# Issue order of the transposed-activation loads at the start of each pass, in a hybrid GLA / sliding-window layer kernel

A Trainium2 kernel in raw Bass for eight cores, reviewed for correctness before it was run.

## The reference

~~~python
import math
import jax, jax.numpy as jnp
from jax import lax
import numpy as np
D_MODEL = 2048
BATCH = 4
SEQ = 4096
DEPTH = 1
D_MIX = D_MODEL
D_GLA = D_MIX // 2
D_SWA = D_MIX - D_GLA
GLA_HEADS = 4
GLA_DK = D_GLA // 2 // GLA_HEADS
GLA_DV = D_GLA // GLA_HEADS
GLA_KW = GLA_HEADS * GLA_DK
GATE_RANK = 16
GATE_TAU = 16.0
GLA_CHUNK = 64
SWA_HEAD_DIM = 64
SWA_Q_HEADS = D_SWA // SWA_HEAD_DIM
SWA_KV_HEADS = 2
SWA_GROUP = SWA_Q_HEADS // SWA_KV_HEADS
SWA_KVW = SWA_KV_HEADS * SWA_HEAD_DIM
WINDOW = 128
D_FF = 4 * D_MODEL
SPLITS = (GLA_KW, GLA_KW, D_GLA, D_GLA, GATE_RANK, D_SWA, SWA_KVW, SWA_KVW)
D_IN = sum(SPLITS)
ALPHA = (2 * DEPTH) ** 0.25
BETA = (8 * DEPTH) ** -0.25
LN_EPS = 1e-5
RMS_EPS = 1e-5
kernel_name = "hybrid_gla_swa_sink_deepnorm"
def split_points():
    pts, acc = [], 0
    for s in SPLITS[:-1]:
        acc += s
        pts.append(acc)
    return pts
def layer_norm(x, g, b):
    xf = x.astype(jnp.float32)
    mu = jnp.mean(xf, axis=-1, keepdims=True)
    var = jnp.mean(jnp.square(xf - mu), axis=-1, keepdims=True)
    y = (xf - mu) * lax.rsqrt(var + LN_EPS) * g.astype(jnp.float32) + b.astype(jnp.float32)
    return y.astype(x.dtype)
def gla_mixer(q, k, v, gk, g_out, norm_w):
    B, S, H, dk = q.shape
    dv = v.shape[-1]
    C = GLA_CHUNK
    nc = S // C
    def to_chunks(t):
        return t.astype(jnp.float32).reshape(B, nc, C, H, t.shape[-1]).transpose(1, 0, 3, 2, 4)
    qc = to_chunks(q) * (dk ** -0.5)
    kc, vc, gc = to_chunks(k), to_chunks(v), to_chunks(gk)
    bc = jnp.cumsum(gc, axis=3)
    causal = jnp.tril(jnp.ones((C, C), dtype=bool))
    def step(state, inp):
        qb, kb, vb, bb = inp
        o_inter = jnp.einsum('bhcd,bhde->bhce', qb * jnp.exp(bb), state)
        diff = bb[:, :, :, None, :] - bb[:, :, None, :, :]
        decay = jnp.exp(jnp.where(causal[:, :, None], diff, -jnp.inf))
        attn = jnp.einsum('bhijd,bhjd->bhij', qb[:, :, :, None, :] * decay, kb)
        o_intra = jnp.einsum('bhij,bhje->bhie', attn, vb)
        b_last = bb[:, :, -1:, :]
        k_dec = kb * jnp.exp(b_last - bb)
        new_state = state * jnp.exp(b_last[:, :, 0, :, None]) + jnp.einsum('bhcd,bhce->bhde', k_dec, vb)
        return new_state, o_inter + o_intra
    state0 = jnp.zeros((B, H, dk, dv), jnp.float32)
    _, oc = lax.scan(step, state0, (qc, kc, vc, bc))
    o = oc.transpose(1, 0, 3, 2, 4).reshape(B, S, H, dv)
    o = o * lax.rsqrt(jnp.mean(jnp.square(o), axis=-1, keepdims=True) + RMS_EPS)
    o = o * norm_w.astype(jnp.float32) * jax.nn.silu(g_out.astype(jnp.float32))
    return o.reshape(B, S, H * dv).astype(q.dtype)
def swa_mixer(q, k, v, sinks):
    B, S, _, dh = q.shape
    W = WINDOW
    nb = S // W
    qb = q.astype(jnp.float32).reshape(B, nb, W, SWA_KV_HEADS, SWA_GROUP, dh)
    def band(t):
        tb = t.astype(jnp.float32).reshape(B, nb, W, SWA_KV_HEADS, dh)
        prev = jnp.concatenate([jnp.zeros_like(tb[:, :1]), tb[:, :-1]], axis=1)
        return jnp.concatenate([prev, tb], axis=2)
    kb, vb = band(k), band(v)
    s = jnp.einsum('bnqhgd,bnkhd->bnhgqk', qb, kb) * (dh ** -0.5)
    qi = jnp.arange(W)[:, None]
    kj = jnp.arange(2 * W)[None, :]
    in_window = (kj > qi) & (kj <= qi + W)
    blk = jnp.arange(nb)[:, None, None]
    valid = in_window[None] & ((blk > 0) | (kj[None] >= W))
    s = jnp.where(valid[None, :, None, None], s, -jnp.inf)
    sink = sinks.astype(jnp.float32).reshape(SWA_KV_HEADS, SWA_GROUP)[None, None, :, :, None, None]
    m = jnp.maximum(jnp.max(s, axis=-1, keepdims=True), sink)
    p = jnp.exp(s - m)
    denom = jnp.sum(p, axis=-1, keepdims=True) + jnp.exp(sink - m)
    o = jnp.einsum('bnhgqk,bnkhd->bnqhgd', p / denom, vb)
    return o.reshape(B, S, SWA_Q_HEADS * dh).astype(q.dtype)
def setup_inputs(seed: int = 0) -> dict:
    key = jax.random.key(seed)
    ks = jax.random.split(key, 12)
    f32 = jnp.float32
    x = jax.random.normal(ks[0], (BATCH, SEQ, D_MODEL), f32)
    col_scale = np.concatenate([np.full((s,), BETA if i in (2, 6, 7) else 1.0, np.float32)
                                for i, s in enumerate(SPLITS)])
    w_in = jax.random.normal(ks[1], (DEPTH, D_MODEL, D_IN), f32) * (D_MODEL ** -0.5) * jnp.asarray(col_scale)
    w_gk2 = jax.random.normal(ks[2], (DEPTH, GATE_RANK, GLA_KW), f32) * (GATE_RANK ** -0.5)
    b_gk = 0.1 * jax.random.normal(ks[3], (DEPTH, GLA_KW), f32)
    gla_norm_w = 1.0 + 0.02 * jax.random.normal(ks[4], (DEPTH, GLA_DV), f32)
    swa_sinks = 0.5 * jax.random.normal(ks[5], (DEPTH, SWA_Q_HEADS), f32)
    w_out = jax.random.normal(ks[6], (DEPTH, D_MIX, D_MODEL), f32) * (D_MIX ** -0.5) * BETA
    ln1_g = 1.0 + 0.02 * jax.random.normal(ks[7], (DEPTH, D_MODEL), f32)
    ln1_b = 0.02 * jax.random.normal(ks[8], (DEPTH, D_MODEL), f32)
    w_up = jax.random.normal(ks[9], (DEPTH, D_MODEL, D_FF), f32) * (D_MODEL ** -0.5)
    w_down = jax.random.normal(ks[10], (DEPTH, D_FF, D_MODEL), f32) * (D_FF ** -0.5) * BETA
    k2 = jax.random.split(ks[11], 2)
    ln2_g = 1.0 + 0.02 * jax.random.normal(k2[0], (DEPTH, D_MODEL), f32)
    ln2_b = 0.02 * jax.random.normal(k2[1], (DEPTH, D_MODEL), f32)
    return {"x": x, "w_in": w_in, "w_gk2": w_gk2, "b_gk": b_gk, "gla_norm_w": gla_norm_w,
            "swa_sinks": swa_sinks, "w_out": w_out, "ln1_g": ln1_g, "ln1_b": ln1_b,
            "w_up": w_up, "w_down": w_down, "ln2_g": ln2_g, "ln2_b": ln2_b}
def reference(x, w_in, w_gk2, b_gk, gla_norm_w, swa_sinks, w_out, ln1_g, ln1_b,
              w_up, w_down, ln2_g, ln2_b):
    B, S, _ = x.shape
    pts = split_points()
    for l in range(DEPTH):
        proj = jnp.einsum('bsd,de->bse', x, w_in[l])
        q_g, k_g, v_g, g_g, gk_lo, q_s, k_s, v_s = jnp.split(proj, pts, axis=-1)
        gk = jax.nn.log_sigmoid((jnp.einsum('bsr,rk->bsk', gk_lo, w_gk2[l]) + b_gk[l]).astype(jnp.float32)) / GATE_TAU
        gla_out = gla_mixer(q_g.reshape(B, S, GLA_HEADS, GLA_DK),
                            k_g.reshape(B, S, GLA_HEADS, GLA_DK),
                            v_g.reshape(B, S, GLA_HEADS, GLA_DV),
                            gk.reshape(B, S, GLA_HEADS, GLA_DK),
                            g_g.reshape(B, S, GLA_HEADS, GLA_DV),
                            gla_norm_w[l])
        swa_out = swa_mixer(q_s.reshape(B, S, SWA_Q_HEADS, SWA_HEAD_DIM),
                            k_s.reshape(B, S, SWA_KV_HEADS, SWA_HEAD_DIM),
                            v_s.reshape(B, S, SWA_KV_HEADS, SWA_HEAD_DIM),
                            swa_sinks[l])
        mix = jnp.einsum('bse,ed->bsd', jnp.concatenate([gla_out, swa_out], axis=-1), w_out[l])
        x = layer_norm(ALPHA * x + mix, ln1_g[l], ln1_b[l])
        hdn = jnp.square(jax.nn.relu(jnp.einsum('bsd,df->bsf', x, w_up[l])))
        ff = jnp.einsum('bsf,fd->bsd', hdn, w_down[l])
        x = layer_norm(ALPHA * x + ff, ln2_g[l], ln2_b[l])
    return x
~~~

## The kernel before

This version read memory that it had not written, or went out of bounds:

~~~text
RuntimeError: Attempt to read data for sbuf tensor xreg0 (id: 7) accessed memory that's uninitialized
~~~

~~~python
import contextlib
import numpy as np
import concourse.bass as bass
import concourse.mybir as mybir
from concourse.bass_utils import run_bass_kernel_spmd
F32 = mybir.dt.float32
BF16 = mybir.dt.bfloat16
AF = mybir.ActivationFunctionType
ALU = mybir.AluOpType
D = 2048
NTOK = 2048
NT = 1024
DFF = 8192
ALPHA = 2.0 ** 0.25
LN_EPS = 1e-5
RMS_EPS = 1e-5
WIN_COLS = 400 + 4 * 768 + 1024
RING = 16384
ENGS = ["pe", "act", "dve", "pool", "sp"]
class Tile:
    __slots__ = ("name", "w", "r")
    def __init__(self, name):
        self.name = name
        self.w = None
        self.r = {}
class Op:
    __slots__ = ("eng", "idx", "fn", "waits", "signal", "stream", "sval")
GRAIN = {"small": 4, "bnst": 96, "negcC": 32, "eC": 32}
class Prog:
    def __init__(self):
        self.ops = {e: [] for e in ENGS}
        self.waited = {e: {} for e in ENGS}
        self.streams = {}
        self.tiles = {}
        self.cache = {}
    def t(self, *key):
        tl = self.tiles.get(key)
        if tl is None:
            tl = Tile(key)
            self.tiles[key] = tl
        return tl
    def pieces(self, ap):
        if isinstance(ap, Tile):
            return [ap]
        name = ap.tensor.name
        if name.startswith("ps"):
            return [self.t(name)]
        dims = tuple((int(s), int(n)) for s, n in ap.ap)
        esz = mybir.dt.size(ap.dtype)
        key = (name, int(ap.offset), dims, esz)
        got = self.cache.get(key)
        if got is not None:
            return got
        grain = GRAIN.get(name, 512)
        off = int(ap.offset) % dims[0][0]
        free = [(s, n) for s, n in dims[1:] if n > 1 and s != 0]
        inner = (1, 1)
        if free:
            inner = free[-1]
            free = free[:-1]
        starts = [off]
        for s, n in free:
            starts = [b + s * i for b in starts for i in range(n)]
        span = (inner[1] - 1) * inner[0] + 1
        ids = set()
        for b in starts:
            ids.update(range(b * esz // grain, ((b + span) * esz - 1) // grain + 1))
        got = [self.t(name, i) for i in sorted(ids)]
        self.cache[key] = got
        return got
    def add(self, eng, fn, reads=(), writes=(), stream=None):
        op = Op()
        op.eng = eng
        op.fn = fn
        op.idx = len(self.ops[eng])
        op.signal = False
        op.stream = stream
        op.sval = None
        rt = [tl for ap in reads for tl in self.pieces(ap)]
        wt = [tl for ap in writes for tl in self.pieces(ap)]
        if stream is not None:
            self.streams[stream] = self.streams.get(stream, 0) + 1
            op.sval = 16 * self.streams[stream]
            wt.append(self.t("stream", stream))
        deps = []
        for tl in rt:
            if tl.w is not None:
                deps.append(tl.w)
        for tl in wt:
            if tl.w is not None:
                deps.append(tl.w)
            deps.extend(tl.r.values())
        best = {}
        for d in deps:
            if d.stream is not None:
                key = ("s", d.stream)
                val = d.sval
            else:
                if d.eng == eng and eng == "pe":
                    continue
                key = ("e", d.eng)
                val = d.idx
            if key not in best or val > best[key][0]:
                best[key] = (val, d)
        waits = []
        wd = self.waited[eng]
        for key, (val, d) in best.items():
            if val <= wd.get(key, -1):
                continue
            wd[key] = val
            waits.append(d)
            if d.stream is None:
                d.signal = True
        op.waits = waits
        rkey = ("s", stream) if stream is not None else ("e", eng)
        for tl in rt:
            tl.r[rkey] = op
        for tl in wt:
            tl.w = op
            tl.r = {}
        self.ops[eng].append(op)
        return op
    def emit(self, block, sems_eng, sems_stream):
        for e in ENGS:
            cnt = 0
            for op in self.ops[e]:
                if op.stream is None and op.signal:
                    cnt += 1
                    op.sval = cnt
        def run(h, e):
            for op in self.ops[e]:
                for d in op.waits:
                    sem = sems_stream[d.stream] if d.stream is not None else sems_eng[d.eng]
                    h.wait_ge(sem, d.sval)
                ins = op.fn(h)
                if op.stream is not None:
                    ins.then_inc(sems_stream[op.stream], 16)
                elif op.signal:
                    ins.then_inc(sems_eng[e], 1)
        block.tensor(lambda h: run(h, "pe"))
        block.scalar(lambda h: run(h, "act"))
        block.vector(lambda h: run(h, "dve"))
        block.gpsimd(lambda h: run(h, "pool"))
        block.sync(lambda h: run(h, "sp"))
def chain(*gens):
    for g in gens:
        yield from g
def advance(g):
    try:
        next(g)
        return True
    except StopIteration:
        return False
def drive(main, *lights):
    debt = [0.0 for _ in lights]
    while advance(main):
        for i, (g, rate) in enumerate(lights):
            debt[i] += rate
            while debt[i] >= 1.0:
                debt[i] -= 1.0
                if not advance(g):
                    debt[i] = -1e9
def build_program():
    nc = bass.Bass("TRN2", target_bir_lowering=False)
    def din(name, shape):
        return nc.dram_tensor(name, shape, F32, kind="ExternalInput").ap()
    x_own = din("x_own", [NTOK, D])
    xT_own = din("xT_own", [D, NTOK])
    xT_prev = din("xT_prev", [D, NTOK])
    w_in = din("w_in", [D, WIN_COLS])
    w_gk2 = din("w_gk2", [16, 512])
    b_gk = din("b_gk", [128, 4])
    normw = din("normw", [1, 256])
    sinks = din("sinks", [128, 8])
    w_out = din("w_out", [D, D])
    lnrow = din("lnrow", [4, D])
    w_up = din("w_up", [D, DFF])
    w_down = din("w_down", [DFF, D])
    masks = din("masks", [128, 4 * 128])
    scanpat = din("scanpat", [128, 512])
    ident_in = din("ident", [128, 128])
    y = nc.dram_tensor("y", [NTOK, D], F32, kind="ExternalOutput").ap()
    w_in_v = w_in.rearrange("(kc p) n -> p kc n", p=128)
    w_out_v = w_out.rearrange("(kc p) n -> p kc n", p=128)
    w_up_v = w_up.rearrange("(kc p) n -> p kc n", p=128)
    w_down_v = w_down.rearrange("(fc p) n -> p fc n", p=128)
    xT_own_v = xT_own.rearrange("(kc p) t -> p kc t", p=128)
    xT_prev_v = xT_prev.rearrange("(kc p) t -> p kc t", p=128)
    es = contextlib.ExitStack()
    with es:
        def sb(name, shape, dtype):
            return es.enter_context(nc.sbuf_tensor(name, shape, dtype))
        WR = sb("wring", [128, RING], BF16)
        XR = [sb(f"xreg{i}", [128, 16384], BF16) for i in range(2)]
        RA = sb("racc", [128, 32768], BF16)
        EX = sb("rext", [128, 8192], BF16)
        EY = sb("rexu", [128, 4096], BF16)
        ident_b = sb("ident_b", [128, 128], BF16)
        ones_b = sb("ones_b", [128, 64], BF16)
        masks_b = sb("masks_b", [128, 4, 128], BF16)
        pat_f = sb("pat_f", [128, 512], F32)
        wgk2_b = sb("wgk2_b", [16, 512], BF16)
        negb = sb("negb", [128, 4], F32)
        normw_bc = sb("normw_bc", [128, 256], F32)
        sinkexp = sb("sinkexp", [128, 8], F32)
        ksT = sb("ksT", [128, 2, 1152], BF16)
        vs = sb("vs", [128, 9, 128], BF16)
        tmpr_t = sb("tmpr", [128, 2, 512], F32)
        S_f = sb("S_f", [128, 4, 256], F32)
        S_b = sb("S_b", [128, 4, 256], BF16)
        negcC = sb("negcC", [128, 4, 8], F32)
        eC = sb("eC", [128, 4, 8], F32)
        small = sb("small", [128, 64], F32)
        bnst = sb("bnst", [128, 8, 4, 6], F32)
        ps = [es.enter_context(nc.psum_tensor(f"ps{i}", [128, 512], F32)) for i in range(8)]
        sems_eng = {e: es.enter_context(nc.semaphore(f"sem_{e}")) for e in ENGS}
        sems_stream = {}
        def f32v(reg, off, n):
            return reg[:, off:off + 2 * n].bitcast(F32)
        c_f = f32v(RA, 0, 4096).rearrange("p (h t) -> p h t", h=4)
        tmpf = [f32v(RA, 8192 + i * 1024, 512) for i in range(4)]
        ktT = [RA[:, 12288 + i * 1024: 12288 + (i + 1) * 1024] for i in range(2)]
        qtT = [RA[:, 14336 + i * 1024: 14336 + (i + 1) * 1024] for i in range(2)]
        kd_tok = [RA[:, 16384 + i * 1024: 16384 + (i + 1) * 1024].rearrange("p (t d) -> p t d", d=128) for i in range(2)]
        v_tok = RA[:, 18432:20480].rearrange("p (t e) -> p t e", e=256)
        gw = f32v(RA, 20480, 2048).rearrange("p (t e) -> p t e", e=256)
        qsT = [RA[:, 24576 + i * 4096: 24576 + (i + 1) * 4096].rearrange("p (c t) -> p c t", c=4) for i in range(2)]
        PT = [EX[:, i * 512:(i + 1) * 512] for i in range(8)]
        swtmp = [f32v(EX, 4096 + i * 1024, 512) for i in range(2)]
        kdT = [EX[:, 6144 + i * 512: 6144 + (i + 1) * 512] for i in range(2)]
        At4 = [EX[:, 7168 + i * 512: 7168 + (i + 1) * 512] for i in range(2)]
        gla_h = [EY[:, i * 2048:(i + 1) * 2048].rearrange("p (t e) -> p t e", e=256) for i in range(2)]
        gkloT = EY[0:16, 0:1024]
        junk = tmpr_t[:, 0, 0:128].bitcast(BF16)
        tmpr = [tmpr_t[:, i, :] for i in range(2)]
        x1b = [EY[:, i * 2048:(i + 1) * 2048] for i in range(2)]
        gbc = f32v(EX, 0, 2048)
        bbc = f32v(EX, 4096, 2048)
        XV = [XR[i][:, :].rearrange("p (k t) -> p k t", k=16) for i in range(2)]
        acc = [f32v(RA, t * 4096, 2048) for t in range(8)]
        def record(P, wplan):
            T = P.t
            wlog = []
            bank_ctr = [0]
            def next_bank():
                i = bank_ctr[0] % 8
                bank_ctr[0] += 1
                return ps[i]
            small_ctr = [0]
            def next_small(n=1):
                if n > 1 and small_ctr[0] % n:
                    small_ctr[0] += n - small_ctr[0] % n
                i = small_ctr[0] % 64
                small_ctr[0] += n
                return small[:, i:i + n]
            def mm(out, lhsT, rhs, start, stop):
                P.add("pe", lambda h: h.matmul(out, lhsT=lhsT, rhs=rhs, start=start, stop=stop), [lhsT, rhs], [out])
            def tr(out, in_):
                P.add("pe", lambda h: h.transpose(out, in_, ident_b[:]), [in_, ident_b[:]], [out])
            def act(out, in_, func, bias=None, scale=None, accum_out=None):
                kw = {}
                rd = [in_]
                wr = [out]
                if bias is not None:
                    kw["bias"] = bias
                    if not isinstance(bias, float):
                        rd.append(bias)
                if scale is not None:
                    kw["scale"] = scale
                    if not isinstance(scale, float):
                        rd.append(scale)
                if accum_out is not None:
                    kw["accum_out"] = accum_out
                    wr.append(accum_out)
                P.add("act", lambda h: h.activation(out, in_, func, **kw), rd, wr)
            def tt(out, in0, in1, op):
                P.add("dve", lambda h: h.tensor_tensor(out, in0, in1, op), [in0, in1], [out])
            def ts(out, in0, s1, s2, op0, op1):
                rd = [in0] + [s for s in (s1, s2) if s is not None and not isinstance(s, float)]
                P.add("dve", lambda h: h.tensor_scalar(out, in0, s1, s2, op0, op1), rd, [out])
            def stt(out, in0, scalar, in1, op0, op1):
                rd = [in0, in1] + ([] if isinstance(scalar, float) else [scalar])
                P.add("dve", lambda h: h.scalar_tensor_tensor(out, in0, scalar, in1, op0, op1), rd, [out])
            def cp(eng, out, in_):
                if eng == "act":
                    P.add("act", lambda h: h.copy(out, in_), [in_], [out])
                else:
                    P.add(eng, lambda h: h.tensor_copy(out, in_), [in_], [out])
            def memset(out, v):
                P.add("dve", lambda h: h.memset(out, v), [], [out])
            def dma(q, stream, out, in_, reads, writes):
                P.add(q, lambda h: h.dma_start(out=out, in_=in_), reads, writes, stream=stream)
            walloc = []
            wrel = set()
            wissued = [0]
            def alloc_w(j):
                while len(walloc) <= j:
                    _, nk, ncols = wplan[len(walloc)]
                    n = nk * ncols
                    lo = walloc[-1][1] if walloc else 0
                    if n == RING // 2:
                        lo = -(-lo // n) * n
                    if lo + n > RING:
                        lo = 0
                    walloc.append((lo, lo + n))
                return walloc[j]
            def w_view(lo, nk, ncols):
                return WR[:, lo:lo + nk * ncols].rearrange("p (k n) -> p k n", n=ncols)
            def issue_w():
                while wissued[0] < len(wplan):
                    j = wissued[0]
                    lo, hi = alloc_w(j)
                    if any(i not in wrel and walloc[i][0] < hi and lo < walloc[i][1] for i in range(max(0, j - 8), j)):
                        break
                    src_ap, nk, ncols = wplan[j]
                    out = w_view(lo, nk, ncols)
                    dma("pool", f"w{j % 6}", out, src_ap, [], [out])
                    wissued[0] += 1
            def load_w(src_ap, nk, ncols):
                i = len(wlog)
                wlog.append((src_ap, nk, ncols))
                if wplan is None:
                    return i, w_view(0, nk, ncols)
                issue_w()
                assert wissued[0] > i
                return i, w_view(alloc_w(i)[0], nk, ncols)
            def release_w(i):
                if wplan is not None:
                    wrel.add(i)
                    issue_w()
            xq = []
            def queue_xT(src_v, pi, reg):
                for half in range(2):
                    for kg in range(4):
                        c0 = pi * NT + half * 512
                        out = XV[reg][:, kg * 4:(kg + 1) * 4, half * 512:(half + 1) * 512]
                        xq.append((f"x{half * 4 + kg}", out, src_v[:, kg * 4:(kg + 1) * 4, c0:c0 + 512]))
            def issue_x(n):
                for _ in range(min(n, len(xq))):
                    s, out, in_ = xq.pop(0)
                    dma("pool", s, out, in_, [], [out])
            queue_xT(xT_prev_v, 0, 0)
            issue_x(4)
            dma("pool", "c0", wgk2_b[:], w_gk2, [], [wgk2_b[:]])
            dma("pool", "c1", ident_b[:], ident_in, [], [ident_b[:]])
            dma("sp", "c2", negb[:], b_gk, [], [negb[:]])
            dma("sp", "c3", pat_f[:], scanpat, [], [pat_f[:]])
            dma("sp", "c4", normw_bc[:], normw.partition_broadcast(128), [], [normw_bc[:]])
            dma("sp", "c5", sinkexp[:], sinks, [], [sinkexp[:]])
            memset(S_f[:], 0.0)
            memset(S_b[:], 0.0)
            memset(ones_b[:], 1.0)
            memset(ksT[:], 0.0)
            memset(vs[:], 0.0)
            ts(negb[:], negb[:], -1.0, None, ALU.mult, ALU.bypass)
            def do_pass(p):
                full = p >= 2
                pi = p % 2
                first_own = p == 2
                tok0 = pi * NT
                xT = XV[p % 2]
                mixT = XV[(p + 1) % 2]
                def proj_fm(wv, c0, m, half, bk):
                    for kc in range(16):
                        mm(bk[0:m, :], wv[:, kc, c0:c0 + m], xT[:, kc, half * 512:(half + 1) * 512], kc == 0, kc == 15)
                def proj_tm(wv, c0, n, t, out_ap):
                    for kc in range(16):
                        mm(out_ap, xT[:, kc, t * 128:(t + 1) * 128], wv[:, kc, c0:c0 + n], kc == 0, kc == 15)
                def misc():
                    wi, wv = load_w(w_in_v[:, :, 0:400], 16, 400)
                    for half in range(2):
                        bk = next_bank()
                        proj_fm(wv, 384, 16, half, bk)
                        cp("act", gkloT[:, half * 512:(half + 1) * 512], bk[0:16, :])
                        yield
                        if full:
                            for g in range(2):
                                bk = next_bank()
                                proj_fm(wv, g * 128, 128, half, bk)
                                cp("act", ksT[:, g, 128 + half * 512: 128 + (half + 1) * 512], bk[:, :])
                                yield
                        elif pi == 1 and half == 1:
                            for g in range(2):
                                bk = next_bank()
                                for kc in range(16):
                                    mm(bk[:, 0:128], wv[:, kc, g * 128:(g + 1) * 128], xT[:, kc, 896:1024], kc == 0, kc == 15)
                                cp("act", ksT[:, g, 1024:1152], bk[:, 0:128])
                            bk = next_bank()
                            proj_tm(wv, 256, 128, 7, bk[:, 0:128])
                            cp("act", vs[:, 8, :], bk[:, 0:128])
                            yield
                        for h in range(4):
                            bk = next_bank()
                            mm(bk[:, :], wgk2_b[:, h * 128:(h + 1) * 128], gkloT[:, half * 512:(half + 1) * 512], True, True)
                            tf = tmpf[(h * 2 + half) % 4]
                            act(tf, bk[:, :], AF.Exp, bias=negb[:, h:h + 1], scale=-1.0)
                            act(tf, tf, AF.Ln, bias=1.0)
                            P.add("dve", lambda hh, o=c_f[:, h, half * 512:(half + 1) * 512], d0=pat_f[:, :], d1=tf:
                                  hh.tensor_tensor_scan(o, d0, d1, 0.0, ALU.mult, ALU.add), [pat_f[:, :], tf],
                                  [c_f[:, h, half * 512:(half + 1) * 512]])
                        if full:
                            yield
                            bk = next_bank()
                            for j in range(4):
                                proj_tm(wv, 256, 128, half * 4 + j, bk[:, j * 128:(j + 1) * 128])
                            cp("act", vs[:, 1 + half * 4: 5 + half * 4, :], bk[:, :].rearrange("p (t e) -> p t e", t=4))
                        yield
                    release_w(wi)
                    ts(negcC[:].rearrange("p h c -> p (h c)"),
                       c_f.rearrange("p h (c t) -> p (h c) t", t=128)[:, :, 127], -1.0 / 16.0, None, ALU.mult, ALU.bypass)
                    act(eC[:].rearrange("p h c -> p (h c)"), negcC[:].rearrange("p h c -> p (h c)"), AF.Exp)
                def gla_proj(h):
                    hb = h % 2
                    base = 400 + h * 768
                    def kd_transposes(half):
                        bkb = next_bank()[:, :].bitcast(BF16)
                        for j in range(4):
                            tr(bkb[:, j * 128:(j + 1) * 128], kdT[half][:, j * 128:(j + 1) * 128])
                        cp("act", kd_tok[hb][:, half * 4:(half + 1) * 4, :], bkb[:, 0:512].rearrange("p (t d) -> p t d", t=4))
                    wi, wv = load_w(w_in_v[:, :, base:base + 384], 16, 384)
                    def k_step(half):
                        bk = next_bank()
                        proj_fm(wv, 0, 128, half, bk)
                        if full:
                            tf = tmpf[half]
                            act(tf, c_f[:, h, half * 512:(half + 1) * 512], AF.Exp, scale=1.0 / 16.0)
                            tt(ktT[hb][:, half * 512:(half + 1) * 512], bk[:, :], tf, ALU.mult)
                        tf = tmpf[2 + half]
                        for j in range(4):
                            cj = half * 4 + j
                            act(tf[:, j * 128:(j + 1) * 128], c_f[:, h, cj * 128:(cj + 1) * 128], AF.Exp,
                                bias=negcC[:, h, cj:cj + 1], scale=1.0 / 16.0)
                        tt(kdT[half], bk[:, :], tf, ALU.mult)
                    def v_step(tq):
                        bk = next_bank()
                        for j in range(2):
                            proj_tm(wv, 128, 256, tq * 2 + j, bk[:, j * 256:(j + 1) * 256])
                        cp("dve" if tq % 2 else "act", v_tok[:, tq * 2:tq * 2 + 2, :], bk[:, :].rearrange("p (t e) -> p t e", t=2))
                    k_step(0)
                    yield
                    k_step(1)
                    kd_transposes(0)
                    yield
                    for tq in range(4):
                        v_step(tq)
                        if tq == 0:
                            kd_transposes(1)
                        yield
                    release_w(wi)
                    if not full:
                        return
                    wi2, wv2 = load_w(w_in_v[:, :, base + 384:base + 768], 16, 384)
                    for half in range(2):
                        bk = next_bank()
                        proj_fm(wv2, 0, 128, half, bk)
                        tf = tmpf[half]
                        act(tf, c_f[:, h, half * 512:(half + 1) * 512], AF.Exp, scale=-1.0 / 16.0)
                        stt(qtT[hb][:, half * 512:(half + 1) * 512], bk[:, :], 128.0 ** -0.5, tf, ALU.mult, ALU.mult)
                        yield
                    for tq in range(4):
                        bk = next_bank()
                        for j in range(2):
                            proj_tm(wv2, 128, 256, tq * 2 + j, bk[:, j * 256:(j + 1) * 256])
                        tf = tmpf[2 + tq % 2]
                        act(tf, bk[:, :], AF.Silu)
                        tt(gw[:, tq * 2:tq * 2 + 2, :], tf.rearrange("p (t e) -> p t e", t=2),
                           normw_bc[:].unsqueeze(1).to_broadcast([128, 2, 256]), ALU.mult)
                        if tq == 3:
                            release_w(wi2)
                        yield
                def gla_chunks(h):
                    hb = h % 2
                    def chunk(t):
                        half = t // 4
                        if full:
                            bo = next_bank()
                            mm(bo[:, 0:256], At4[half][:, (t % 4) * 128:(t % 4 + 1) * 128], v_tok[:, t, :], True, False)
                            mm(bo[:, 0:256], qtT[hb][:, t * 128:(t + 1) * 128], S_b[:, h, :], False, True)
                        bu = next_bank()
                        mm(bu[:, 0:256], kd_tok[hb][:, t, :], v_tok[:, t, :], True, True)
                        stt(S_f[:, h, :], S_f[:, h, :], eC[:, h, t:t + 1], bu[:, 0:256], ALU.mult, ALU.add)
                        if full:
                            ss = next_small()
                            act(junk, bo[:, 0:256], AF.Square, accum_out=ss)
                            cp("act", S_b[:, h, :], S_f[:, h, :])
                            ln_ = next_small()
                            act(ln_, ss, AF.Ln, bias=RMS_EPS, scale=1.0 / 256.0)
                            rs = next_small()
                            act(rs, ln_, AF.Exp, scale=-0.5)
                            stt(gla_h[hb][:, t, :], bo[:, 0:256], rs, gw[:, t, :], ALU.mult, ALU.mult)
                        elif t == 7 and pi == 1:
                            cp("act", S_b[:, h, :], S_f[:, h, :])
                    def tpose(t):
                        bkb = next_bank()[:, :].bitcast(BF16)
                        for ec in range(2):
                            tr(bkb[:, ec * 128:(ec + 1) * 128], gla_h[hb][:, t, ec * 128:(ec + 1) * 128])
                        cp("act" if t % 2 else "dve", mixT[:, 2 * h:2 * h + 2, t * 128:(t + 1) * 128],
                           bkb[:, 0:256].rearrange("p (e t) -> p e t", e=2))
                    if full:
                        for half in range(2):
                            bk = next_bank()
                            for j in range(4):
                                t = half * 4 + j
                                mm(bk[:, j * 128:(j + 1) * 128], ktT[hb][:, t * 128:(t + 1) * 128],
                                   qtT[hb][:, t * 128:(t + 1) * 128], True, True)
                            tt(At4[half].rearrange("p (c t) -> p c t", c=4), bk[:, :].rearrange("p (c t) -> p c t", c=4),
                               masks_b[:, 0, :].unsqueeze(1).to_broadcast([128, 4, 128]), ALU.mult)
                        yield
                    for t in range(8):
                        if full and t:
                            tpose(t - 1)
                        chunk(t)
                        yield
                    if full:
                        tpose(7)
                        yield
                def swa_proj(g):
                    base = 400 + 4 * 768 + g * 512
                    wi, wv = load_w(w_in_v[:, :, base:base + 512], 16, 512)
                    for half in range(2):
                        for c in range(4):
                            bk = next_bank()
                            proj_fm(wv, c * 128, 128, half, bk)
                            cp("dve" if c % 2 else "act", qsT[g][:, c, half * 512:(half + 1) * 512], bk[:, :])
                            if half == 1 and c == 3:
                                release_w(wi)
                            yield
                def swa_blocks(g):
                    def st1(b):
                        for pq in range(2):
                            for kb in range(2):
                                bk = next_bank()
                                kcol = (b + kb) * 128
                                mm(bk[:, :], ksT[pq * 64:(pq + 1) * 64, g, kcol:kcol + 128],
                                   qsT[g][pq * 64:(pq + 1) * 64, :, b * 128:(b + 1) * 128], True, True)
                                mi = 1 if kb == 1 else (3 if (first_own and b == 0) else 2)
                                pt = PT[(b % 2) * 4 + pq * 2 + kb]
                                act(pt, bk[:, :], AF.Exp, scale=0.125)
                                ptv = pt.rearrange("p (c t) -> p c t", c=4)
                                tt(ptv, ptv, masks_b[:, mi, :].unsqueeze(1).to_broadcast([128, 4, 128]), ALU.mult)
                    def st2(b):
                        bn_ = next_bank()
                        bd_ = next_bank()
                        for pq in range(2):
                            for kb in range(2):
                                mm(bn_[pq * 64:(pq + 1) * 64, :], vs[:, b + kb, g * 64:(g + 1) * 64],
                                   PT[(b % 2) * 4 + pq * 2 + kb], kb == 0, kb == 1)
                        for pq in range(2):
                            for kb in range(2):
                                mm(bd_[pq * 64:(pq + 1) * 64, :], ones_b[:, :], PT[(b % 2) * 4 + pq * 2 + kb], kb == 0, kb == 1)
                        sw = swtmp[b % 2]
                        tt(sw.rearrange("p (c t) -> p c t", c=4), bd_[:, :].rearrange("p (c t) -> p c t", c=4),
                           sinkexp[:, g * 4:(g + 1) * 4].unsqueeze(2).to_broadcast([128, 4, 128]), ALU.add)
                        act(sw, sw, AF.Ln)
                        act(sw, sw, AF.Exp, scale=-1.0)
                        tt(mixT[:, 8 + 4 * g: 12 + 4 * g, b * 128:(b + 1) * 128],
                           bn_[:, :].rearrange("p (c t) -> p c t", c=4), sw.rearrange("p (c t) -> p c t", c=4), ALU.mult)
                    st1(0)
                    yield
                    for b in range(8):
                        if b + 1 < 8:
                            st1(b + 1)
                            yield
                        st2(b)
                        yield
                def carry():
                    for g in range(2):
                        cp("dve", ksT[:, g, 0:128], ksT[:, g, 1024:1152])
                    cp("dve", vs[:, 0, :], vs[:, 8, :])
                if not full:
                    drive(misc())
                    if p == 0:
                        dma("pool", "c6", masks_b[:].rearrange("p a b -> p (a b)"), masks, [], [masks_b[:]])
                    queue_xT(xT_prev_v if p == 0 else xT_own_v, 1 - pi, (p + 1) % 2)
                    last = None
                    for h in range(4):
                        issue_x(2)
                        if last is None:
                            drive(gla_proj(h))
                        else:
                            drive(gla_proj(h), (last, 1.5))
                            drive(last)
                        last = gla_chunks(h)
                    drive(last)
                    if pi == 1:
                        carry()
                    return
                if first_own:
                    act(sinkexp[:], sinkexp[:], AF.Exp)
                swa = chain(swa_blocks(0), swa_blocks(1))
                drive(misc())
                drive(swa_proj(0))
                drive(swa_proj(1), (swa, 1.0))
                drive(gla_proj(0), (swa, 1.0))
                g0, g1, g2, g3 = [gla_chunks(h) for h in range(4)]
                drive(gla_proj(1), (swa, 0.5), (g0, 1.0))
                drive(g0)
                drive(gla_proj(2), (swa, 0.5), (g1, 1.0))
                drive(g1)
                drive(swa)
                if pi == 0:
                    carry()
                proj3 = gla_proj(3)
                for _ in range(9):
                    advance(proj3)
                    advance(g2)
                drive(proj3, (g2, 1.0), (g3, 1.0))
                drive(g2)
                def load_res(t):
                    dma("sp", f"z{t}", acc[t], x_own[tok0 + t * 128: tok0 + (t + 1) * 128, :], [], [acc[t]])
                wo = [load_w(w_out_v[:, :, q * 512:(q + 1) * 512], 16, 512) for q in range(2)]
                wov = [wo[0][1], wo[1][1]]
                for q in (2, 3):
                    out = XR[p % 2][:, (q - 2) * 8192:(q - 1) * 8192].rearrange("p (k n) -> p k n", n=512)
                    dma("pool", f"wo{q}", out, w_out_v[:, :, q * 512:(q + 1) * 512], [], [out])
                    wov.append(out)
                for t in range(4):
                    load_res(t)
                def op_unit(q, t):
                    bk = next_bank()
                    for kc in range(16):
                        mm(bk[:, :], mixT[:, kc, t * 128:(t + 1) * 128], wov[q][:, kc, :], kc == 0, kc == 15)
                    zq = acc[t][:, q * 512:(q + 1) * 512]
                    stt(zq, zq, ALPHA, bk[:, :], ALU.mult, ALU.add)
                    P.add("dve", lambda hh, o=bnst[:, t, q, :], i=zq: hh.bn_stats(o, i), [zq], [bnst[:, t, q, :]])
                def normalise(t):
                    mv = next_small(2)
                    st = bnst[:, t].rearrange("p a b -> p (a b)")
                    P.add("dve", lambda hh, o=mv, i=st: hh.bn_aggr(o, i), [st], [mv])
                    ln_ = next_small()
                    act(ln_, mv[:, 1:2], AF.Ln, bias=LN_EPS)
                    rs = next_small()
                    act(rs, ln_, AF.Exp, scale=-0.5)
                    nm = next_small()
                    stt(nm, mv[:, 0:1], -1.0, rs, ALU.mult, ALU.mult)
                    act(acc[t], acc[t], AF.Identity, bias=nm, scale=rs)
                def affine(t):
                    tt(acc[t], acc[t], gbc, ALU.mult)
                    tt(acc[t], acc[t], bbc, ALU.add)
                def load_affine(i):
                    dma("sp", "gb0", gbc, lnrow[2 * i:2 * i + 1, :].partition_broadcast(128), [], [gbc])
                    dma("sp", "gb1", bbc, lnrow[2 * i + 1:2 * i + 2, :].partition_broadcast(128), [], [bbc])
                def to_x1T(t):
                    xb = x1b[t % 2]
                    for g8 in range(2):
                        bkb = next_bank()[:, :].bitcast(BF16)
                        for j in range(8):
                            dc = g8 * 8 + j
                            tr(bkb[:, j * 128:(j + 1) * 128], xb[:, dc * 128:(dc + 1) * 128])
                        cp("act" if g8 else "dve", mixT[:, g8 * 8:(g8 + 1) * 8, t * 128:(t + 1) * 128],
                           bkb.rearrange("p (k t) -> p k t", k=8))
                def ln1(t):
                    normalise(t)
                    yield
                    affine(t)
                    act(x1b[t % 2], acc[t], AF.Copy)
                    yield
                    yield
                    to_x1T(t)
                    yield
                def ln2(t):
                    normalise(t)
                    yield
                    affine(t)
                    dma("sp", f"y{t}", y[tok0 + t * 128: tok0 + (t + 1) * 128, :], acc[t], [acc[t]], [])
                    yield
                lns = []
                def step_lns():
                    for g in list(lns):
                        if not advance(g):
                            lns.remove(g)
                for q in range(4):
                    for t in range(4):
                        op_unit(q, t)
                        if q == 0:
                            advance(g3)
                        if q == 1 and t == 0:
                            drive(g3)
                            load_affine(0)
                            for t2 in range(4, 8):
                                load_res(t2)
                        step_lns()
                        if q == 3:
                            lns.append(ln1(t))
                for q in range(2):
                    for t in range(4, 8):
                        op_unit(q, t)
                        step_lns()
                    release_w(wo[q][0])
                for t in range(4, 8):
                    for q in (2, 3):
                        op_unit(q, t)
                        step_lns()
                    lns.append(ln1(t))
                hdn = XV[p % 2]
                def up_unit(wv, fcl, fc, half):
                    bk = next_bank()
                    for kc in range(16):
                        mm(bk[:, :], wv[:, kc, fcl * 128:(fcl + 1) * 128], mixT[:, kc, half * 512:(half + 1) * 512], kc == 0, kc == 15)
                    tf = tmpr[half]
                    act(tf, bk[:, :], AF.Relu)
                    tt(hdn[:, fc, half * 512:(half + 1) * 512], tf, tf, ALU.mult)
                def up_w(s, u):
                    c0 = s * 2048 + u * 512
                    return load_w(w_up_v[:, :, c0:c0 + 512], 16, 512)
                for s in range(4):
                    u0 = 0
                    if s == 0:
                        pair = [up_w(0, 0), up_w(0, 1)]
                        for half in range(2):
                            for u in range(2):
                                for fcl in range(4):
                                    if half == 1 and lns:
                                        while lns:
                                            step_lns()
                                    up_unit(pair[u][1], fcl, u * 4 + fcl, half)
                                    step_lns()
                                if half == 1:
                                    release_w(pair[u][0])
                        u0 = 2
                    for u in range(u0, 4):
                        wi, wv = up_w(s, u)
                        for fcl in range(4):
                            for half in range(2):
                                up_unit(wv, fcl, u * 4 + fcl, half)
                        release_w(wi)
                    if s == 0:
                        load_affine(1)
                    if s == 3 and pi == 0:
                        queue_xT(xT_own_v, 1, (p + 1) % 2)
                    for q in range(4):
                        wi, wv = load_w(w_down_v[:, s * 16:(s + 1) * 16, q * 512:(q + 1) * 512], 16, 512)
                        issue_x(2)
                        for t in range(8):
                            bk = next_bank()
                            for fc in range(16):
                                mm(bk[:, :], hdn[:, fc, t * 128:(t + 1) * 128], wv[:, fc, :], fc == 0, fc == 15)
                            zq = acc[t][:, q * 512:(q + 1) * 512]
                            if s == 0:
                                stt(zq, zq, ALPHA, bk[:, :], ALU.mult, ALU.add)
                            else:
                                tt(zq, zq, bk[:, :], ALU.add)
                            if s == 3:
                                P.add("dve", lambda hh, o=bnst[:, t, q, :], i=zq: hh.bn_stats(o, i), [zq], [bnst[:, t, q, :]])
                                if q == 3:
                                    step_lns()
                                    lns.append(ln2(t))
                        release_w(wi)
                while lns:
                    step_lns()
            for p in range(4):
                do_pass(p)
            P.add("sp", lambda h: h.nop(), [T("stream", f"y{t}") for t in range(8)], [])
            return wlog
        plan = record(Prog(), None)
        P = Prog()
        record(P, plan)
        for s in P.streams:
            sems_stream[s] = es.enter_context(nc.semaphore(f"sem_{s}"))
        block = es.enter_context(nc.Block())
        P.emit(block, sems_eng, sems_stream)
    return nc
def host_layout(x, w_in, w_gk2, b_gk, gla_norm_w, swa_sinks, w_out, ln1_g, ln1_b, w_up, w_down, ln2_g, ln2_b):
    f = np.float32
    w = np.asarray(w_in[0], f)
    qg, kg, vg, gg = w[:, 0:512], w[:, 512:1024], w[:, 1024:2048], w[:, 2048:3072]
    gk = w[:, 3072:3088]
    qs, ks, vsw = w[:, 3088:4112], w[:, 4112:4240], w[:, 4240:4368]
    cols = [ks[:, 0:64], ks[:, 0:64], ks[:, 64:128], ks[:, 64:128], vsw, gk]
    for h in range(4):
        cols += [kg[:, h * 128:(h + 1) * 128], vg[:, h * 256:(h + 1) * 256], qg[:, h * 128:(h + 1) * 128], gg[:, h * 256:(h + 1) * 256]]
    cols.append(qs)
    w_in_r = np.ascontiguousarray(np.concatenate(cols, axis=1))
    assert w_in_r.shape == (D, WIN_COLS)
    sinks = np.zeros((128, 8), f)
    sk = np.asarray(swa_sinks[0], f)
    for g in range(2):
        for c in range(4):
            for p in range(2):
                sinks[p * 64:(p + 1) * 64, g * 4 + c] = sk[8 * g + 2 * c + p]
    lnrow = np.stack([np.asarray(a[0], f) for a in (ln1_g, ln1_b, ln2_g, ln2_b)])
    j = np.arange(128)[:, None]
    i = np.arange(128)[None, :]
    causal = (j <= i).astype(f)
    cur = (j <= i).astype(f)
    prev = (j > i).astype(f)
    scanpat = np.ones((128, 512), f)
    scanpat[:, ::128] = 0.0
    common = {
        "w_in": w_in_r,
        "w_gk2": np.ascontiguousarray(np.asarray(w_gk2[0], f)),
        "b_gk": np.ascontiguousarray(np.asarray(b_gk[0], f).reshape(4, 128).T),
        "normw": np.ascontiguousarray(np.asarray(gla_norm_w[0], f)[None, :]),
        "sinks": sinks,
        "w_out": np.ascontiguousarray(np.asarray(w_out[0], f)),
        "lnrow": lnrow,
        "w_up": np.ascontiguousarray(np.asarray(w_up[0], f)),
        "w_down": np.ascontiguousarray(np.asarray(w_down[0], f)),
        "scanpat": scanpat,
        "ident": np.eye(128, dtype=f),
    }
    xs = np.asarray(x, f)
    in_maps = []
    for c in range(8):
        b, half = c // 2, c % 2
        m = dict(common)
        own = xs[b, half * NTOK:(half + 1) * NTOK]
        m["x_own"] = np.ascontiguousarray(own)
        m["xT_own"] = np.ascontiguousarray(own.T)
        m["xT_prev"] = np.ascontiguousarray(xs[b, 0:NTOK].T) if half == 1 else np.zeros((D, NTOK), f)
        prev0 = prev if half == 1 else np.zeros((128, 128), f)
        m["masks"] = np.ascontiguousarray(np.concatenate([causal, cur, prev, prev0], axis=1))
        in_maps.append(m)
    return in_maps
_NC_CACHE = {}
def kernel(x, w_in, w_gk2, b_gk, gla_norm_w, swa_sinks, w_out, ln1_g, ln1_b, w_up, w_down, ln2_g, ln2_b):
    in_maps = host_layout(x, w_in, w_gk2, b_gk, gla_norm_w, swa_sinks, w_out, ln1_g, ln1_b, w_up, w_down, ln2_g, ln2_b)
    if "nc" not in _NC_CACHE:
        _NC_CACHE["nc"] = build_program()
    res = run_bass_kernel_spmd(_NC_CACHE["nc"], in_maps, core_ids=list(range(8)))
    out = np.empty((4, 4096, D), np.float32)
    for c in range(8):
        b, half = c // 2, c % 2
        out[b, half * NTOK:(half + 1) * NTOK] = res.results[c]["y"]
    return out
~~~

## The change

Each pass projects from a transposed activation block in `XV[p % 2]`. The block arrives as eight casting DMAs held in the queue `xq` and issued a few at a time between weight loads. The change drains what is left of that queue when `misc()` starts, right after its weight load is issued. The second token half of the first block is then loaded before the projections read it, and the first half and the weights still go first.

~~~diff
--- before.py
+++ after.py
@@ -367,8 +367,9 @@
                     for kc in range(16):
                         mm(out_ap, xT[:, kc, t * 128:(t + 1) * 128], wv[:, kc, c0:c0 + n], kc == 0, kc == 15)
                 def misc():
                     wi, wv = load_w(w_in_v[:, :, 0:400], 16, 400)
+                    issue_x(8)
                     for half in range(2):
                         bk = next_bank()
                         proj_fm(wv, 384, 16, half, bk)
                         cp("act", gkloT[:, half * 512:(half + 1) * 512], bk[0:16, :])
~~~

## The check

The check is the build for the chip, then a run in the instruction-level simulator with its race detector on. The run must end, and the outputs must be finite and agree with the reference within bounds. The ways it can end:

A. it passes
B. a data race: two accesses to the same memory (SBUF, PSUM or DRAM) that nothing orders, a PSUM bank conflict among them
C. a semaphore race: a wait that different increments can meet, or an increment or clear that is not ordered with a wait and can change what the wait sees
D. deadlock or hang: instructions wait on each other for ever, whether the build finds the cycle, the simulator stops, or the run times out
E. NaN or inf turns up in an output or on the way
F. wrong values: finite, but they differ from the reference by more than the check allows
G. a read of memory that was never written or still holds another tile's data, or an access out of bounds
H. the build refuses the kernel: no space, an operand or instruction that the hardware rules do not allow, or a check of the builder such as low-precision accumulation
I. the chip stops the program with an error

## The review, before the run

**The changed line.** `queue_xT(xT_prev_v, 0, 0)` queues eight loads and `issue_x(4)` issues half 0. `misc()` now issues the other four (`x4`..`x7`) before any half-1 matmul is recorded, so the earlier uninitialised read of `xreg0` is closed. In passes 1 and 2 the queue is already empty, because four heads times `issue_x(2)` is eight. In pass 3 it is empty after four `issue_x(2)` calls in the `s == 3` down loop. Those loads overwrite pass 2's `mixT`, whose last readers, the up units, are already recorded.

**Ordering machinery.**
- `Prog.add` makes each op wait on earlier-recorded ops only, and every engine runs in record order, so no wait cycle can form.
- Every DMA writes its `("stream", …)` tile. One semaphore therefore never has two DMAs in flight, and its 16·n waits are unambiguous.
- PSUM is tracked per bank. Where ACT and DVE both read `bo`, the chain `ss` → `ln_` → `rs` orders them.
- The weight ring is guarded by `wrel`. Allocation is unchanged from a version that built.

The tracker preserves record order, so a buffer reused too early in that order gives clean synchronisation and wrong data. The single-copy buffers need a trip count.

**`v_tok` (one copy, `RA[:, 18432:20480]`).** `drive(gla_proj(1), (swa, 0.5), (g0, 1.0))` advances the projection first.
- Step 1 is `k_step(0)`, then g0 builds `At4`.
- Step 2 is `k_step(1)`, then `chunk(0)`.
- Step 3 is `v_step(0)`, which overwrites tiles 0 and 1 with head 1, then `chunk(1)` reads tile 1.

Chunks 1 to 7 of head 0 therefore use head 1's v. Heads 1 and 2 suffer the same way. In passes 0 and 1 at rate 1.5, only chunks 0 to 6 are done when `v_step(3)` overwrites tile 7. These errors are finite but large.

**`qtT[1]` against the residual load (least trusted).** `qtT[1]` is `RA[15360:16384]`. `acc[3]` is `f32v(RA, 12288, 2048)`, that is `RA[12288:16384]`, so it covers both `ktT` and both `qtT`.
- `proj3` has 12 yields, and nine are consumed in the explicit loop.
- The following `drive` gives g3 three advances: `At4`, `chunk(0)` and `chunk(1)`.
- Then `for t in range(4): load_res(t)` loads fp32 `x_own` over `qtT[1]`.
- Chunks 2 to 7 of g3 run later, through `advance(g3)` in the `q == 0` units and `drive(g3)`. Each still executes `mm(bo[:, 0:256], qtT[hb][:, t * 128:(t + 1) * 128], S_b[:, h, :], False, True)`.

The tracker makes PE wait for that DMA, so PE reads fp32 residual bytes as bf16. No `op_unit` rewrites that part of `acc[3]` first: q = 0 touches only its first 512 floats.

Every even bf16 element is the low half of an fp32 word, nearly random bits. Its exponent field is all ones about once in 256, which is NaN or inf. An even token column has 128 such elements, so about 39% of those columns contain one, and others hold huge finite values.

The result goes through `AF.Square`, `AF.Ln`, `rs` and `gla_h` into `mixT` kc 6 and 7. The output projection spreads it over the token's whole row, then LayerNorm, the FFN and `y`. This happens in both pass 2 and pass 3.

**Checked and safe.**
- `gw` is single, but its tiles are rewritten only from step 9, behind the chunks that read them.
- `At4`, `gla_h`, `kd_tok`, and `load_res(4..7)` after `drive(g3)` are in order.
- `mixT` tiles are transposed before `op_unit(0, t)` reads them.
- `ksT`, `vs`, `S_f` and `S_b` are set by memset, and masks load in pass 0.
- Decay exponents stay moderate, roughly 128·0.8/16 ≈ 6.4.

The clobbered `qtT[1]` should put non-finite values in the output, so non-finite output outranks the finite `v_tok` error.

A 0.04, B 0.03, C 0.01, D 0.02, E 0.67, F 0.15, G 0.06, H 0.01, I 0.01

Forecast: E

## The result

The version produced NaN or inf.

~~~text
NonfiniteError: racc has 25 nan elements, 0.152587890625%
~~~

## The repair

A later version passed the same check. Against the failing version:

~~~diff
--- before.py
+++ after.py
@@ -219,17 +219,17 @@
             return reg[:, off:off + 2 * n].bitcast(F32)
         c_f = f32v(RA, 0, 4096).rearrange("p (h t) -> p h t", h=4)
         tmpf = [f32v(RA, 8192 + i * 1024, 512) for i in range(4)]
-        ktT = [RA[:, 12288 + i * 1024: 12288 + (i + 1) * 1024] for i in range(2)]
-        qtT = [RA[:, 14336 + i * 1024: 14336 + (i + 1) * 1024] for i in range(2)]
-        kd_tok = [RA[:, 16384 + i * 1024: 16384 + (i + 1) * 1024].rearrange("p (t d) -> p t d", d=128) for i in range(2)]
-        v_tok = RA[:, 18432:20480].rearrange("p (t e) -> p t e", e=256)
-        gw = f32v(RA, 20480, 2048).rearrange("p (t e) -> p t e", e=256)
-        qsT = [RA[:, 24576 + i * 4096: 24576 + (i + 1) * 4096].rearrange("p (c t) -> p c t", c=4) for i in range(2)]
+        qsT = [RA[:, 12288 + i * 4096: 12288 + (i + 1) * 4096].rearrange("p (c t) -> p c t", c=4) for i in range(2)]
+        ktT = [RA[:, 20480 + i * 1024: 20480 + (i + 1) * 1024] for i in range(2)]
+        qtT = [RA[:, 22528 + i * 1024: 22528 + (i + 1) * 1024] for i in range(2)]
+        kd_tok = [RA[:, 24576 + i * 1024: 24576 + (i + 1) * 1024].rearrange("p (t d) -> p t d", d=128) for i in range(2)]
+        v_tok = [r.rearrange("p (t e) -> p t e", e=256) for r in (RA[:, 26624:28672], EY[:, 2048:4096])]
+        gw = f32v(RA, 28672, 2048).rearrange("p (t e) -> p t e", e=256)
         PT = [EX[:, i * 512:(i + 1) * 512] for i in range(8)]
         swtmp = [f32v(EX, 4096 + i * 1024, 512) for i in range(2)]
         kdT = [EX[:, 6144 + i * 512: 6144 + (i + 1) * 512] for i in range(2)]
         At4 = [EX[:, 7168 + i * 512: 7168 + (i + 1) * 512] for i in range(2)]
-        gla_h = [EY[:, i * 2048:(i + 1) * 2048].rearrange("p (t e) -> p t e", e=256) for i in range(2)]
+        gla_h = [EY[:, 1024 + i * 256:1280 + i * 256] for i in range(4)]
         gkloT = EY[0:16, 0:1024]
         junk = tmpr_t[:, 0, 0:128].bitcast(BF16)
         tmpr = [tmpr_t[:, i, :] for i in range(2)]
@@ -436,7 +436,7 @@
                         bk = next_bank()
                         for j in range(2):
                             proj_tm(wv, 128, 256, tq * 2 + j, bk[:, j * 256:(j + 1) * 256])
-                        cp("dve" if tq % 2 else "act", v_tok[:, tq * 2:tq * 2 + 2, :], bk[:, :].rearrange("p (t e) -> p t e", t=2))
+                        cp("dve" if tq % 2 else "act", v_tok[hb][:, tq * 2:tq * 2 + 2, :], bk[:, :].rearrange("p (t e) -> p t e", t=2))
                     k_step(0)
                     yield
                     k_step(1)
@@ -475,10 +475,10 @@
                         half = t // 4
                         if full:
                             bo = next_bank()
-                            mm(bo[:, 0:256], At4[half][:, (t % 4) * 128:(t % 4 + 1) * 128], v_tok[:, t, :], True, False)
+                            mm(bo[:, 0:256], At4[half][:, (t % 4) * 128:(t % 4 + 1) * 128], v_tok[hb][:, t, :], True, False)
                             mm(bo[:, 0:256], qtT[hb][:, t * 128:(t + 1) * 128], S_b[:, h, :], False, True)
                         bu = next_bank()
-                        mm(bu[:, 0:256], kd_tok[hb][:, t, :], v_tok[:, t, :], True, True)
+                        mm(bu[:, 0:256], kd_tok[hb][:, t, :], v_tok[hb][:, t, :], True, True)
                         stt(S_f[:, h, :], S_f[:, h, :], eC[:, h, t:t + 1], bu[:, 0:256], ALU.mult, ALU.add)
                         if full:
                             ss = next_small()
@@ -488,13 +488,13 @@
                             act(ln_, ss, AF.Ln, bias=RMS_EPS, scale=1.0 / 256.0)
                             rs = next_small()
                             act(rs, ln_, AF.Exp, scale=-0.5)
-                            stt(gla_h[hb][:, t, :], bo[:, 0:256], rs, gw[:, t, :], ALU.mult, ALU.mult)
+                            stt(gla_h[t % 4], bo[:, 0:256], rs, gw[:, t, :], ALU.mult, ALU.mult)
                         elif t == 7 and pi == 1:
                             cp("act", S_b[:, h, :], S_f[:, h, :])
                     def tpose(t):
                         bkb = next_bank()[:, :].bitcast(BF16)
                         for ec in range(2):
-                            tr(bkb[:, ec * 128:(ec + 1) * 128], gla_h[hb][:, t, ec * 128:(ec + 1) * 128])
+                            tr(bkb[:, ec * 128:(ec + 1) * 128], gla_h[t % 4][:, ec * 128:(ec + 1) * 128])
                         cp("act" if t % 2 else "dve", mixT[:, 2 * h:2 * h + 2, t * 128:(t + 1) * 128],
                            bkb[:, 0:256].rearrange("p (e t) -> p e t", e=2))
                     if full:
~~~

## Which parts matter

Each of these was run through the same check:

- only the part of the repair at lines 232 to 232 (from `gla_h = [EY[:, i * 2048:(i + 1) * 2048].rearrange("p (t e) -> p t e", `) of the failing version: was refused by the build ("IndexError: too many indices for AP: access pattern is 2-dimensional, but 3 were indexed /   line 161, in drive: if not advance(g): /   line 150, in advance: next(g)")
- only the part of the repair at lines 439 to 439 (from `cp("dve" if tq % 2 else "act", v_tok[:, tq * 2:tq * 2 + 2, :], bk[:, :`) of the failing version: was refused by the build ("IndexError: too many indices for AP: access pattern is 2-dimensional, but 3 were indexed /   line 156, in drive: while advance(main): /   line 150, in advance: next(g)")
- only the part of the repair at lines 478 to 481 (from `mm(bo[:, 0:256], At4[half][:, (t % 4) * 128:(t % 4 + 1) * 128], v_tok[`) of the failing version: was refused by the build ("IndexError: too many indices for AP: access pattern is 2-dimensional, but 3 were indexed /   line 161, in drive: if not advance(g): /   line 150, in advance: next(g)")
- only the part of the repair at lines 491 to 491 (from `stt(gla_h[hb][:, t, :], bo[:, 0:256], rs, gw[:, t, :], ALU.mult, ALU.m`) of the failing version: was refused by the build ("IndexError: list index out of range /   line 161, in drive: if not advance(g): /   line 150, in advance: next(g)")
- only the part of the repair at lines 497 to 497 (from `tr(bkb[:, ec * 128:(ec + 1) * 128], gla_h[hb][:, t, ec * 128:(ec + 1) `) of the failing version: was refused by the build ("IndexError: slice (Some(0), Some(128), None) for dimension 1 is out of range [0, 8] for [128, 8, 256] /   line 161, in drive: if not advance(g): /   line 150, in advance: next(g)")
- the repair without its part at lines 222 to 227 (from `ktT = [RA[:, 12288 + i * 1024: 12288 + (i + 1) * 1024] for i in range(`) of the failing version: was refused by the build ("IndexError: too many indices for AP: access pattern is 2-dimensional, but 3 were indexed /   line 156, in drive: while advance(main): /   line 150, in advance: next(g)")

## Why

**The lines.** Two views of one buffer overlap while both are in use:

- `qtT = [RA[:, 14336 + i * 1024: 14336 + (i + 1) * 1024] for i in range(2)]` puts `qtT[1]` at `RA[15360:16384]`.
- `acc = [f32v(RA, t * 4096, 2048) for t in range(8)]` puts `acc[3]` at `RA[12288:16384]`.

**Order of events in pass 2.**
- `proj3` has 12 yields, and the loop `for _ in range(9):` takes nine.
- `drive(proj3, (g2, 1.0), (g3, 1.0))` sees three more, so g3 gets three advances: building `At4`, `chunk(0)` and `chunk(1)`.
- Next, `for t in range(4): load_res(t)` records the fp32 residual load into `acc[3]`.
- After `op_unit(0, 0)`, `advance(g3)` records `chunk(2)`. Its second matmul reads `qtT[hb][:, t * 128:(t + 1) * 128]`, now columns 1664 to 1727 of an fp32 `x_own` tile.

`Prog.add` follows record order, so the PE waits for the `z3` DMA and then reads its bytes. The accesses are ordered, so the race detector has nothing to report.

**The message.** 25 is 0.152587890625% of 16384, which is 128 × 128, the size of one `qtT` chunk operand. Half of its bf16 elements are low halves of fp32 words. About one in 256 of those 8192 has an all-ones exponent, so about 32 NaN are expected, against the 25 reported. Other 128 × 128 operands in `racc` (`ktT`, `kd_tok`, slices of `c_f`) hold freshly computed finite values when they are read. The message names neither chunk nor pass. `chunk(2)` of head 3 in pass 2 is the first such read by code order.

**The repair.** The new layout moves `ktT` and `qtT` to `RA[20480:24576]`, inside `acc[5]`. `kd_tok` and the first `v_tok` go inside `acc[6]`, and `gw` inside `acc[7]`. `load_res(4..7)` follows `drive(g3)`, so these views are dead by then. `qsT` takes the space under `acc[3]` and `acc[4]`; its last reader has been recorded by `drive(swa)`. This cures the NaN by removing the overlap in time; it does not hide a check.

**The other lines.** `v_tok` becomes two buffers picked by `hb`. That addresses a second, finite fault. In `drive(gla_proj(1), (swa, 0.5), (g0, 1.0))`, `v_step(0)` overwrites tiles 0 and 1 before g0's `chunk(1)` reads tile 1. The second copy sits in `EY[2048:4096]`, formerly `gla_h[1]`. So `gla_h` shrinks to four slots, enough because `tpose` runs one chunk behind. These lines do not touch the bytes the message is about.

**What the runs of parts decide.** Nothing about cause. Every one was refused with an index or slice error, because the list-shaped views and their uses must change together.

**Not settled.** The new addresses alone, with one `v_tok` and the old `gla_h`, are not run. By the code they should remove this NaN and leave wrong finite values from `v_tok`. The failing version's added `issue_x(8)` plays no part in the overlap. It let the run go past the earlier uninitialised read of `xreg0`.

## On a chip

Yes, by the code: the semaphores make the PE wait for the residual DMA, and the matmul then multiplies by fp32 bytes taken as bf16, so NaN and wrong finite values would flow through `gla_h` and `mixT` into `y`; the RMS scaling by `rs` keeps merely huge finite values from passing on as such. No chip run is shown.

## The review in hindsight

The review named the cause and the right letter. The deciding step was laying the two element ranges side by side ("`qtT[1]` is `RA[15360:16384]`. `acc[3]` is `f32v(RA, 12288, 2048)`") and then counting yields to find that chunks 2 to 7 of g3 run after `load_res`. It also asked whether the clobbered bytes could be non-finite, and that separated this fault from the finite `v_tok` error it had found as well.

One small inexactness: it placed the failure in the output ("should put non-finite values in the output"). The message names `racc`, so the run stopped earlier; the element count fits one `qtT` chunk operand read by a matmul. The review's own one-in-256 rate, applied to one 128 × 128 operand, gives about 32 NaN, close to the 25 reported.

## What to carry to other kernels

When one buffer is carved into several views, write down each view's range and the last step that reads it, counted in generator yields, before trusting a load into an overlapping view. A dependency tracker that follows record order orders a too-early overwrite cleanly, so the race detector stays silent and only the data is wrong. fp32 bytes read as bf16 bring NaN at about one in 256 of the low halves, so such an overlap can show as a non-finite operand. A fix that gets a run past an early stop may only uncover a fault that was already there.
